# A change to a kernel

A Trainium2 kernel in raw Bass for eight cores. Each change is traced through the code before it is run; then its result is given, and at the end why.

## The inputs

From the reference program:

~~~python
D_MODEL = 1024
BATCH = 1
SEQ = 512
DEPTH = 1
MEM_LEN = 256
EPS = 1e-6
M_HEADS = 4
M_INNER = 2 * D_MODEL
M_HD = M_INNER // M_HEADS
M_CONV = 4
M_CHUNK = 128
A_HEADS = 8
A_QK = D_MODEL // 16
A_V = 2 * A_QK
A_WIDTH = A_HEADS * A_V
Q_BLOCK = 128
X_HEADS = 4
X_HD = D_MODEL // X_HEADS
X_WIDTH = X_HEADS * X_HD
REL_BUCKETS = 32
REL_MAX_DIST = 128
D_FF = 2816
N_BRANCH = 3
IN_SIZES = [M_INNER, M_INNER, M_HEADS, M_HEADS,
            A_HEADS * 2 * A_QK, A_HEADS * 2 * A_QK, A_WIDTH,
            X_WIDTH, N_BRANCH * D_MODEL]
IN_WIDTH = sum(IN_SIZES)
IN_SPLITS = [int(s) for s in np.cumsum(IN_SIZES)[:-1]]
kernel_name = 'hybrid_mlstm_diffattn_xattn_block'
~~~

The reference program's inputs, by name, type and shape, before any split over the cores:

~~~text
x: float32 [1, 512, 1024]
mem: float32 [1, 256, 1024]
positions: int32 [512]
rel_bias: float32 [32, 8]
ffn1_norm: float32 [1, 1024]
ffn1_w_gu: float32 [1, 1024, 5632]
ffn1_w_down: float32 [1, 2816, 1024]
mix_norm: float32 [1, 1024]
mem_norm: float32 [1, 1024]
w_in: float32 [1, 1024, 11272]
b_if: float32 [1, 8]
b_gate: float32 [1, 3072]
m_conv_w: float32 [1, 4, 2048]
m_conv_b: float32 [1, 2048]
m_wq: float32 [1, 4, 512, 512]
m_wk: float32 [1, 4, 512, 512]
m_wv: float32 [1, 4, 512, 512]
m_head_norm: float32 [1, 2048]
a_lam_q1: float32 [1, 64]
a_lam_k1: float32 [1, 64]
a_lam_q2: float32 [1, 64]
a_lam_k2: float32 [1, 64]
a_head_norm: float32 [1, 1024]
w_mem_kv: float32 [1, 1024, 2048]
w_branch_m: float32 [1, 2048, 1024]
w_branch_a: float32 [1, 1024, 1024]
w_branch_x: float32 [1, 1024, 1024]
w_out: float32 [1, 1024, 1024]
ffn2_norm: float32 [1, 1024]
ffn2_w_gu: float32 [1, 1024, 5632]
ffn2_w_down: float32 [1, 2816, 1024]
final_norm: float32 [1024]
~~~

## The kernel

This version passes the check below. Parts that the changes do not touch are left out, as marked.

~~~python
from contextlib import ExitStack
import numpy as np
import concourse.bass as bass
from concourse import mybir
F32 = mybir.dt.float32
F32R = mybir.dt.float32r
BF16 = mybir.dt.bfloat16
I32 = mybir.dt.int32
ALU = mybir.AluOpType
ACT = mybir.ActivationFunctionType
AX = mybir.AxisListType
CORES = 8
P = 128
S = 512
Q = S // CORES
OWN = slice(S - Q, S)
D = 1024
KD = D // P
# ... lines 19 to 21 left out
COLS = 256
# ... lines 23 to 26 left out
M_HEADS = 4
M_INNER = 2 * D
M_HD = M_INNER // M_HEADS
MK = M_HD // P
XM = M_HEADS * MK
# ... lines 32 to 34 left out
X_HD = D // X_HEADS
# ... lines 36 to 38 left out
A_SCALE = A_QK ** -0.5
X_SCALE = X_HD ** -0.5
HIDE = -1e30
KEYS4 = S // 4
QSTEP = 16
BSTEPS = Q // QSTEP
HALF = D // 2
C_XM, C_O, C_IF = 0, M_INNER, 2 * M_INNER
C_QA = C_IF + 2 * M_HEADS
C_KA, C_VA, C_QX, C_G = C_QA + D, C_QA + 2 * D, C_QA + 3 * D, C_QA + 4 * D
F_ROW = 32
GU = F // COLS
PARTS = ((0, 4), (4, 8), (8, GU))
LAST = len(PARTS) - 1
MEM_UNITS = (5, 6, 8, 9)
# ... lines 54 to 60 stand in the diff
    if h + 1 < M_HEADS:
        return ("xm", 2 * (h + 1)), ("xm", 2 * (h + 1) + 1)
    return (("ka", 0), ("ka", 1)) if h + 1 == M_HEADS else (("ka", 2), ("ka", 3))
def next_fill(h):
    return fill_blocks(h + 1)[0] if h + 1 < M_HEADS else ("ka", 2)
def fill_shape(name):
    return name, f"w_{name[0]}", name[1], KD, COLS, True
def side_blocks(h):
    if h == QA_HEAD:
        return [(("qa", c), "w_qa", c, 2, D, False) for c in range(4)]
    return [(("g", GATE[h], c), "w_g", 4 * GATE[h] + c, 2, D, False) for c in range(4)]
def weight_blocks():
    order = []
    def split(name, tensor, index, kts=KD, cols=COLS):
# ... lines 75 to 80 stand in the diff
            split(("up1", i), "gu1", GU + i)
            if i + 1 < GU:
                split(("gate1", i + 1), "gu1", i + 1)
        for c in range(4):
            split(("down1", p, c), f"down1_{p}", c, 2 * (hi - lo))
    split(("if", 0), "w_if", 0, KD, P)
    order.append(fill_shape(("xm", 0)))
    for c in range(4):
        plain(("qx", c), "w_qx", c, 2, D)
    order.append(fill_shape(("xm", 1)))
    for h in range(X_HEADS):
        plain(("xk", h), "w_xk", h, 2, D)
    for h in range(M_HEADS):
        if h:
            plain(("wv", h - 1), "wv", h - 1, MK, M_HD)
        f0, f1 = fill_blocks(h)
        order.append(fill_shape(f0))
# ... lines 98 to 123 stand in the diff
    for i in range(GU + 2):
        if i < GU:
            for kh in range(2):
                plain(("gu2", i, kh), "gu2", 2 * i + kh, 4, 2 * COLS)
        if i >= 2:
            plain(("down2", i - 2), "down2", i - 2, 2, D)
    return order
BLOCKS = weight_blocks()
NUMBER = {b[0]: n for n, b in enumerate(BLOCKS)}
SPLIT = [n for n, b in enumerate(BLOCKS) if b[5]]
SPLIT_NO = {n: i for i, n in enumerate(SPLIT)}
HALVED = [b[0] for b in BLOCKS if b[0][0] in ("down1", "xm", "ka")]
HALF_NO = {name: i for i, name in enumerate(HALVED)}
def hi_slots():
    held = [-1] * HI_SLOTS
    out = []
    for i, n in enumerate(SPLIT):
        later = i - SPLIT_NO[NUMBER[("if", 0)]] - 1
        slot = (later % HI_SLOTS) if later < 0 else later % HI_LATER
        out.append((slot, held[slot]))
        held[slot] = n
    return out
# ... lines 146 to 152 stand in the diff
    held = [-1 if gate is None else NUMBER[gate] for _, gate in SLOTS]
    loads = [0] * len(SLOTS)
    out = []
    for n in range(len(BLOCKS)):
        slot = min((s for s in range(len(SLOTS)) if held[s] < n), key=lambda s: held[s])
        loads[slot] += 1 if n else 0
        out.append((slot, loads[slot], held[slot]))
        held[slot] = n
    return out
RING = ring()
TURNS = ["qx"] + [f"x{_h}" for _h in range(X_HEADS)]
for _h in range(M_HEADS):
    TURNS += [f"q{_h}"] + ([f"y{_h - 1}"] if _h else []) + [f"k{_h}"] + ([] if _h else ["yx"]) + (["qa"] if _h == QA_HEAD else []) + [f"p{_h}"]
TURNS += [f"y{M_HEADS - 1}"]
TURN = {n: i for i, n in enumerate(TURNS)}
ROWS = [n for n in TURNS if n[0] != "y" or n == "yx"]
ROW = {n: i for i, n in enumerate(ROWS)}
# ... lines 170 to 181 left out
def build_in(nc, t, ctx):
# ... lines 183 to 185 left out
    def at(name, kb, shape, dtype=F32):
        return nc.alloc_sbuf_tensor_at(name, shape, dtype, offset=base + int(kb * KB))
# ... lines 188 to 204 left out
    smalls = at("smalls", 116.5, [P, 64])
# ... lines 206 to 226 left out
    xo = at("xo", 200, [P, HALF])
    h_own = at("h_own", 202, [P, KD, Q])
    mem_tok = at("mem_tok", 120, [P, MT, D])
# ... lines 230 to 233 left out
    g_sig = at("g_sig", 0, [P, 3, HALF])
    ym = at("ym", 6, [P, XM, Q])
    q_x = at("q_x", 10, [P, KD, Q])
    yx = at("yx", 12, [P, KD, Q])
# ... lines 238 to 255 left out
    tok = [at(f"tok{i}", 96 + 2 * i, [P, HALF]) for i in range(2)]
    q_f = at("q_f", 100, [P, MK, Q])
    qk_f = at("qk_f", 101, [P, MK, Q])
    s_w = at("s_w", 102, [P, NT, Q])
    s_row = at("s_row", 110.5, [P, COLS])
    pv_f = at("pv_f", 103, [P, MK, Q])
    qa_bd = at("qa_bd", 104, [P, A_HEADS, P])
    o_f = at("o_f", 108, [P, COLS])
    y_t = at("y_t", 109, [P, COLS])
    junk = at("junk", 110, [P, COLS], BF16)
    ka = [at(f"ka{i}", 48 + 2 * i, [P, S]) for i in range(A_HEADS)]
    x_tok = at("x_tok", 64, [P, NT, D])
    bias_sb = [at(f"bias_sb{i}", 80 + 2 * i, [P, S]) for i in range(4)]
# ... lines 269 to 279 stand in the diff
    act2 = [at(f"act2_{i}", 110.5 + 0.5 * i, [P, P]) for i in range(2)]
    fin_gain = at("fin_gain", 14, [P, HALF])
    y_out = at("y_out", 0, [P, HALF])
    w_raw = [at(f"w_raw{i}", kb, [P, 2048]) for i, (kb, _) in enumerate(SLOTS)]
    w_lo = [at(f"w_lo{i}", kb, [P, 2048], F32R) for i, (kb, _) in enumerate(SLOTS)]
    w_hi = [at(f"w_hi{i}", 176 + 8 * i, [P, 2048], F32R) for i in range(HI_SLOTS)]
    ident = cst[:, C_IDENT:C_IDENT + P]
    ident_r = at("ident_r", 207, [P, P], F32R)
    fold = cst[:, C_FOLD:C_FOLD + P]
    stack = cst[:, C_FOLD:C_FOLD + Q]
    mask = cst[:, C_MASK:C_MASK + Q]
    bias_dram = nc.dram_tensor("bias_dram", [A_HEADS * 4, Q, KEYS4], F32, kind="Internal").ap()
    pair = [ctx.enter_context(nc.psum_tensor(f"pair{i}", [P, 2, S], F32)) for i in range(4)]
    def bank(b):
        return pair[b // 2][:, b % 2, :]
# ... lines 295 to 330 left out
    tok_made, y_tok_made, tok_turned, fm_made = sem("tok_made"), sem("y_tok_made"), sem("tok_turned"), sem("fm_made")
    xm_made, tap_made, conv_made, silu_made = sem("xm_made"), sem("tap_made"), sem("conv_made"), sem("silu_made")
    o_made, bg_loaded, g_added, g_sig_made = sem("o_made"), sem("bg_loaded"), sem("g_added"), sem("g_sig_made")
# ... lines 334 to 344 left out
    bm_used, bx_used = sem("bm_used"), sem("bx_used")
# ... lines 346 to 352 left out
    def done(engine, name):
        engine.wait_ge(block_done, NUMBER[name] + 1)
    def tile_done(engine, name, j):
        if j == 0:
            engine.wait_ge(half_done, HALF_NO[name] + 1)
        else:
            done(engine, name)
    @block.sync
    def _(sp):
# ... lines 362 to 368 left out
        for n, (name, tensor, index, kts, cols, _) in enumerate(BLOCKS):
# ... lines 370 to 374 left out
            sp.dma_start(w_raw[slot][:, 0:kts * cols].rearrange("p (k c) -> p k c", c=cols), t[tensor][index])\
# ... lines 376 to 378 left out
        for half in range(2):
# ... lines 380 to 383 left out
    def _(pool):
# ... lines 385 to 401 left out
        for half in range(2):
            pool.dma_start(g_sig[half_rows(half), :, :].rearrange("q b c -> q (b c)"),
                           t["b_gate"][half:half + 1, :].to_broadcast([Q, 3 * HALF])).then_inc(bg_loaded, 16)
        done(pool, ("xv", 3))
# ... lines 406 to 415 left out
        for half in range(2):
            pool.dma_start(fin_gain[half_rows(half), :], t["fin_gain"][half:half + 1, :].to_broadcast([Q, HALF]))\
# ... lines 418 to 421 left out
    def _(act):
        a = nc.scalar
        chain = [0]
        def link(ins):
            chain[0] += 1
            ins.then_inc(chain_a, 1)
            act.wait_ge(chain_a, chain[0])
        def hi(n):
# ... lines 430 to 438 left out
        def ahead(name):
            hi(SPLIT[SPLIT_NO[NUMBER[name]] + AHEAD])
        def hi_of(name):
            hi(NUMBER[name])
        def ln_table():
            link(a.activation(smalls[:, 49:50], eps_c[:, 0:1], ACT.Ln))
        def rsqrt_mean(count, out, ln, src, n):
            ln_table()
            act.wait_ge(norm_summed, count)
            link(a.activation(ln, src, ACT.Ln, bias=eps_c[:, 0:1], scale=1.0 / n))
            a.activation(out, ln, ACT.Exp, scale=-0.5).then_inc(root_made, 1)
        act.wait_ge(consts_made, 3)
        a.activation(smalls[:, 48:49], eps_c[:, 0:1], ACT.Square)
        act.wait_ge(gains_loaded, 16)
        def x_hi(k):
# ... lines 454 to 456 left out
            a.activation(h_hl[:, 0, k, :], xT[:, k, :], ACT.Copy, scale=pcol("ffn1_norm", k)).then_inc(x_hi_made, 1)
# ... lines 458 to 466 left out
        hi(1)
        for g in range(4):
            a.activation(sq[:, 2 * g:2 * g + 2, :], xT[:, 2 * g:2 * g + 2, :], ACT.Square).then_inc(sq_made, 1)
        rsqrt_mean(ROOT["ffn1"], rinv[:, :], lnv[:, :], bank(4), D)
# ... lines 471 to 475 left out
        def mem_rows(n):
            act.wait_ge(mem_turned, n + 1)
            a.activation(mem_tok[:, n // 2, n % 2 * HALF:(n % 2 + 1) * HALF], bank(6), ACT.Copy).then_inc(mem_tok_made, 1)
# ... lines 479 to 483 left out
        for p, (lo, hi_) in enumerate(PARTS):
            for i in range(lo, hi_):
# ... lines 486 to 491 left out
                a.activation(act_hl[:, 0, 2 * (i - lo):2 * (i - lo) + 2, :], act_f[:, :, :], ACT.Copy)\
                    .then_inc(act_hi_made, 1)
                if i == 1:
                    act.wait_ge(mem_loaded, 16)
                    a.activation(mem_sq[:, :, :], mem_f[:, :, :], ACT.Square).then_inc(mem_sq_made, 1)
                if i == 2:
                    rsqrt_mean(ROOT["mem"], mem_rinv, lnv[:, 0:MEM], bank(5)[:, 0:MEM], D)
                if i in MEM_UNITS:
                    mem_rows(MEM_UNITS.index(i))
# ... lines 501 to 504 left out
            for m in range(KD):
                if m % 2 == 0:
                    ahead(("down1", p, m // 2))
                if p == LAST:
                    act.wait_ge(x_added, p * KD + m + 1)
                    a.activation(h_hl[:, 0, m, :], xT[:, m, :], ACT.Copy, scale=pcol("mix_norm", m)).then_inc(h_hi_made, 1)
                    if m >= 3:
                        act.wait_ge(mix_sq_added, m - 2)
                    a.activation(sqb[m % 2][:, :] if m else sq_sum[:, :], xT[:, m, :], ACT.Square)\
                        .then_inc(mix_sq_made, 1)
        act.wait_ge(bias_stored, 64 * BSTEPS)
        rsqrt_mean(ROOT["mix"], mix_rinv[:, :], lnv[:, :], bank(2), D)
        act.wait_ge(xo_turned, 1)
        a.activation(xo[:, :], bank(6), ACT.Copy).then_inc(xo_made, 1)
        def rows(name, src):
            i = ROW[name]
            if i >= 2:
                act.wait_ge(tok_turned, TURN[ROWS[i - 2]] + 1)
            a.activation(tok[i % 2][:, 0:src.shape[1]], src, ACT.Copy).then_inc(tok_made, 1)
        def tap3(x):
            h, e = divmod(x, MK)
            act.wait_ge(xm_made, x + 1)
            a.activation(xc[h % 2][:, e, :], xm_f[h % 2][:, e, 3:3 + S], ACT.Identity, bias=pcol("m_conv_b", x),
                         scale=pcol("m_conv_w", 16 * 3 + x)).then_inc(tap_made, 1)
# ... lines 529 to 543 left out
        link(a.activation(g_a[:, :], g_a[:, :], ACT.Exp, scale=-1.0))
# ... lines 545 to 547 left out
        done(act, ("qx", 3))
# ... lines 549 to 554 left out
        for h in range(2):
            done(act, ("xk", h))
# ... lines 557 to 559 left out
        for h in range(2, X_HEADS):
            done(act, ("xk", h))
# ... lines 562 to 566 left out
        def x_exps():
            act.wait_ge(x_max, 1)
            for p in range(2):
                ins = a.activation(p_x[:, p, :], bank(3)[:, p * MEM:(p + 1) * MEM], ACT.Exp,
                                   bias=smalls[:, 18 + p:19 + p], scale=X_SCALE, accum_out=smalls[:, 20 + p:21 + p])
            ins.then_inc(x_exp, 1)
        def x_turns():
            act.wait_ge(x_turned, 1)
            a.activation(x_T[:, :, :, :].rearrange("p a b c -> p (a b c)"), bank(3), ACT.Copy).then_inc(x_T_made, 1)
        def pm_copy(n):
            act.wait_ge(pm_summed, n + 1)
            a.activation(pm[n // 2][:, n % 2 * 2:n % 2 * 2 + 2, :],
                         bank(2 + n % 2).rearrange("p (k c) -> p k c", k=2), ACT.Copy).then_inc(pm_made, 1)
# ... lines 580 to 586 stand in the diff
            link(a.activation(smalls[:, 41:42], bank(7)[:, 386:387], ACT.Ln, bias=eps_c[:, 0:1], scale=1.0 / M_HD))
            a.activation(smalls[:, 42:43], smalls[:, 41:42], ACT.Exp, scale=-0.5).then_inc(rms_made, 1)
        for h in range(M_HEADS):
            f0, f1 = fill_blocks(h)
            more = h + 1 < M_HEADS
            x0 = MK * (h + 1)
            def after_tile(f, j):
                if more:
                    tap3(x0 + 2 * f + j)
            if h:
                act.wait_ge(pv_ready, h)
                rows(f"p{h - 1}", bank(6)[:, COLS:])
            after_tile(0, 0)
# ... lines 600 to 608 left out
            done(act, ("wq", h))
# ... lines 610 to 612 left out
            done(act, ("o", h, 1))
            if h:
                act.wait_ge(y_tok_made, h)
            a.activation(o_f[:, :], bank(4)[:, 0:COLS], ACT.Sigmoid).then_inc(o_made, 1)
            if h == 0:
                x_turns()
                for n in range(4):
                    pm_copy(n)
            token_major(h, 0)
            done(act, ("wk", h))
            rows(f"k{h}", bank(5)[:, 0:COLS])
            token_major(h, 1)
            if h == 0:
                done(act, ("xv", 3))
                rows("yx", bank(3))
            hi_of(f1)
            token_major(h, 2)
            if h == QA_HEAD:
                done(act, ("qa", 3))
                rows("qa", bank(4))
            else:
                act.wait_ge(g_added, GATE[h] + 1)
                a.activation(g_sig[:, GATE[h], :], g_sig[:, GATE[h], :], ACT.Sigmoid).then_inc(g_sig_made, 1)
            hi_of(next_fill(h))
            after_tile(1, 0)
            token_major(h, 3)
            act.wait_ge(scored, h + 1)
            a.activation(s_row[:, :], bank(6)[:, 0:COLS], ACT.Copy).then_inc(s_row_made, 1)
            if more:
                silu(x0 + 2)
            after_tile(1, 1)
            if more:
                silu(x0 + 3)
        def exps(e):
            act.wait_ge(a_shifted, e + 1)
            a.activation(probs[e % 2][:, :], probs[e % 2][:, :], ACT.Exp, bias=smalls[:, 8 + e % 2:9 + e % 2],
                         scale=A_SCALE, accum_out=smalls[:, 10 + e % 2:11 + e % 2]).then_inc(a_exp, 1)
        def x_tok_copy(i):
            act.wait_ge(xt2_summed, i + 1)
            st, c = divmod(i, 2)
            a.activation(x_tok[:, st, c * HALF:(c + 1) * HALF], bank(2 - i % 2 * 2), ACT.Copy,
                         scale=r_tok[:, st:st + 1]).then_inc(xt2_made, 1)
# ... lines 655 to 659 left out
        def a_rms(half):
            done(act, ("va", 2 * half + 1))
            sq2, ln2 = smalls[:, 24 + 2 * half:26 + 2 * half], smalls[:, 56 + 2 * half:58 + 2 * half]
            for j in range(2):
                ins = a.activation(junk[:, j * P:(j + 1) * P], bank(4 + half)[:, j * P:(j + 1) * P], ACT.Square,
# ... lines 665 to 667 left out
            link(a.activation(ln2, sq2, ACT.Ln, bias=eps_c[:, 0:1], scale=1.0 / P))
            a.activation(smalls[:, 28 + 2 * half:30 + 2 * half], ln2, ACT.Exp, scale=-0.5).then_inc(a_r_made, 1)
# ... lines 670 to 693 left out
        def mg_copy(n):
            act.wait_ge(mg_turned, n + 1)
            a.activation(mg[:, 4 * n:4 * n + 4, :], turned(6 + n), ACT.Copy).then_inc(mg_made, 1)
        def rms(first, out):
            for n in range(2):
                act.wait_ge(x2_made, first + n + 1)
                a.activation(m_t[:, quarter(n)], xo[:, quarter(n)], ACT.Square,
# ... lines 701 to 703 left out
            link(a.activation(smalls[:, 45:46], bank(7)[:, 386:387], ACT.Ln, bias=eps_c[:, 0:1], scale=1.0 / D))
            a.activation(out, smalls[:, 45:46], ACT.Exp, scale=-0.5).then_inc(root_made, 1)
# ... lines 706 to 712 left out
        for i in range(GU + 1):
            if i < GU:
                done(act, ("gu2", i, 1))
                if i >= 2:
                    act.wait_ge(act2_made, i - 1)
                a.activation(gs2[i % 2][:, :], bank(i % 2)[:, 0:P], ACT.Silu, scale=smalls[:, 46:47])\
# ... lines 719 to 723 left out
    def _(dve):
        v = nc.vector
        chain = [0]
        def link(ins):
            chain[0] += 1
            ins.then_inc(chain_d, 1)
            dve.wait_ge(chain_d, chain[0])
        def lo(n):
# ... lines 732 to 737 left out
        def ahead(name):
            lo(SPLIT[SPLIT_NO[NUMBER[name]] + AHEAD])
        def lo_of(name):
            lo(NUMBER[name])
        def cols_bc(cols, tiles):
            return cols.unsqueeze(2).to_broadcast([P, tiles, Q])
        def positions():
# ... lines 745 to 755 left out
            v.scalar_tensor_tensor(out=pos_r[:, :], in0=pos_hf[:, :], scalar=65536.0, in1=pos_lf[:, :], op0=ALU.mult,
                                   op1=ALU.add).then_inc(pos_made, 1)
# ... lines 758 to 797 left out
        def scale_gate(i):
            done(dve, ("gate1", i))
# ... lines 800 to 808 left out
        lo(1)
        for g in range(1, 4):
            dve.wait_ge(sq_made, g + 1)
            link(v.tensor_tensor(sq[:, 0:2, :], sq[:, 0:2, :], sq[:, 2 * g:2 * g + 2, :], ALU.add))
        v.tensor_tensor(sq[:, 0, :], sq[:, 0, :], sq[:, 1, :], ALU.add).then_inc(sq_added, 1)
# ... lines 814 to 817 left out
        def add_square(m):
# ... lines 819 to 821 left out
            v.tensor_tensor(sq_sum[:, :], sq_sum[:, :], sqb[m % 2][:, :], ALU.add).then_inc(mix_sq_added, 1)
        for p, (first, last) in enumerate(PARTS):
            for i in range(first, last):
# ... lines 825 to 831 left out
                done(dve, ("up1", i))
# ... lines 833 to 839 left out
                if i == 1:
                    dve.wait_ge(mem_sq_made, 1)
                    for n in (4, 2, 1):
                        ins = v.tensor_tensor(mem_sq[:, 0:n, :], mem_sq[:, 0:n, :], mem_sq[:, n:2 * n, :], ALU.add)
# ... lines 844 to 856 left out
            for m in range(KD):
# ... lines 858 to 860 left out
                v.scalar_tensor_tensor(out=xT[:, m, :], in0=bank(4 + m % 4), scalar=0.5, in1=xT[:, m, :],
                                       op0=ALU.mult, op1=ALU.add).then_inc(x_added, 1)
# ... lines 863 to 872 left out
        link(v.tensor_scalar(g_pen[:, :], valid[0:M_HEADS, :], -1.0, -HIDE, ALU.add, ALU.mult))
# ... lines 874 to 884 left out
        def taps(x):
            h, e = divmod(x, MK)
            dve.wait_ge(tap_made, x + 1)
            for tap in range(3):
                ins = v.scalar_tensor_tensor(out=xc[h % 2][:, e, :], in0=xm_f[h % 2][:, e, tap:tap + S],
                                             scalar=pcol("m_conv_w", 16 * tap + x), in1=xc[h % 2][:, e, :],
                                             op0=ALU.mult, op1=ALU.add)
# ... lines 892 to 894 left out
        def turned_copy(name, dst, b=7, tiles=MK):
            dve.wait_ge(tok_turned, TURN[name] + 1)
            v.tensor_copy(dst, turned(b, tiles)).then_inc(fm_made, 1)
        xm_copy(0)
        done(dve, ("if", 0))
# ... lines 900 to 904 left out
        link(v.scalar_tensor_tensor(out=g_a[:, :], in0=g_f[:, :], scalar=0.0, in1=g_a[:, :], op0=ALU.min,
                                    op1=ALU.subtract))
        link(v.tensor_tensor(g_a[:, :], g_a[:, :], g_val[:, :], ALU.mult))
        link(v.tensor_tensor_scan(g_b[:, :], one_row[:, :], g_a[:, :], 0.0, ALU.mult, ALU.add))
        link(v.tensor_tensor(g_i[:, :], g_i[:, :], g_b[:, :], ALU.subtract))
        link(v.tensor_tensor(g_i[:, :], g_i[:, :], g_pen[:, :], ALU.add))
# ... lines 911 to 931 left out
        for h in range(M_HEADS):
            for st in range(NT):
                src, c = bank(6)[:, h * Q:(h + 1) * Q], tokc[:, st, h:h + 1]
                if st < NT - 1:
                    ins = v.tensor_scalar(wT[:, h, st, :], src, c, None, ALU.add)
                else:
                    ins = v.scalar_tensor_tensor(out=wT[:, h, st, :], in0=src, scalar=c, in1=mask, op0=ALU.add,
                                                 op1=ALU.add)
        ins.then_inc(w_arg, 1)
        link(v.tensor_tensor(smalls[:, 6:7], smalls[:, 3:4], smalls[:, 2:3], ALU.subtract))
        link(v.tensor_scalar(lamc[Q:P, :], smalls[Q:P, 6:7], -LAM_INIT, None, ALU.add))
# ... lines 943 to 953 left out
        def yx_copy():
            dve.wait_ge(tok_turned, TURN["yx"] + 1)
            for p in range(2):
                ins = v.tensor_copy(yx[:, 4 * p:4 * p + 4, :].rearrange("p (a j) q -> p j a q", a=2),
                                    bank(7)[:, p * MEM:(p + 1) * MEM].rearrange("p (j a q) -> p j a q", j=2, a=2))
            ins.then_inc(fm_made, 1)
        def pv_copy(h):
            dve.wait_ge(pv_ready, h + 1)
            den, d = bank(7)[:, 384:385], smalls[:, 38:39]
            link(v.scalar_tensor_tensor(out=d, in0=den, scalar=-1.0, in1=em_c[:, h:h + 1], op0=ALU.mult, op1=ALU.max))
            link(v.tensor_tensor(d, den, d, ALU.max))
            v.reciprocal(smalls[:, 36:37], d).then_inc(den_made, 1)
            turned_copy(f"p{h}", pv_f[:, :, :])
        def y_tok(h):
            dve.wait_ge(o_made, h + 1)
# ... lines 969 to 975 stand in the diff
            v.tensor_tensor(ym[:, MK * h:MK * (h + 1), :], turned(7), cols_bc(pcol("m_head_norm", MK * h, MK), MK),
                            ALU.mult).then_inc(fm_made, 1)
        def qa_copy():
            dve.wait_ge(zeros_made, 1)
            dve.wait_ge(tok_turned, TURN["qa"] + 1)
            for half in range(2):
                r = half_rows(half)
                ins = v.tensor_copy(qa_bd[r, :, r], turned(7, A_HEADS)[r])
            ins.then_inc(fm_made, 1)
        def ka_copy(e):
            tile_done(dve, ("ka", e // 2), e % 2)
            v.tensor_tensor(ka[e][:, :], bank(e % 2), mix_rinv[:, :], ALU.mult).then_inc(ka_made, 1)
        for h in range(M_HEADS):
# ... lines 989 to 1016 left out
            if h != QA_HEAD:
                if h == 0:
                    dve.wait_ge(bg_loaded, 32)
                b = GATE[h]
                done(dve, ("g", b, 3))
                v.tensor_tensor(g_sig[:, b, :], bank(4), g_sig[:, b, :], ALU.add).then_inc(g_added, 1)
# ... lines 1023 to 1027 left out
                taps(x0 + 2)
            else:
                ka_copy(2)
            dve.wait_ge(s_turned, h + 1)
            if h == 0:
                dve.wait_ge(w_made, 1)
            for half in range(2):
                st = slice(2 * half, 2 * half + 2)
                keys = bank(6)[:, COLS:].rearrange("p (j a q) -> p a j q", a=2, q=Q)[:, half]
                ins = v.scalar_tensor_tensor(out=s_w[:, st, :], in0=keys, scalar=M_SCALE, in1=wT[:, h, st, :],
                                             op0=ALU.mult, op1=ALU.mult)
            ins.then_inc(sw_made, 1)
            if more:
                xm_copy(x0 + 3)
# ... lines 1042 to 1047 stand in the diff
            if e >= 2:
                dve.wait_ge(a_turned, e - 1)
            top = smalls[:, 12 + e % 2:13 + e % 2]
            link(v.tensor_tensor_reduce(probs[e % 2][:, :], bank(4 + e % 2), bias_sb[e % 4][:, :], 1.0, HIDE * 10,
                                        ALU.add, ALU.max, top))
            v.tensor_scalar(smalls[:, 8 + e % 2:9 + e % 2], top, -A_SCALE, None, ALU.mult).then_inc(a_shifted, 1)
        def mix(e):
            dve.wait_ge(a_exp, e + 1)
            r = smalls[:, 14 + e % 2:15 + e % 2]
            link(v.reciprocal(r, smalls[:, 10 + e % 2:11 + e % 2]))
            link(v.tensor_tensor(r, r, lamc[:, :], ALU.mult))
            v.tensor_scalar(probs[e % 2][:, :], probs[e % 2][:, :], r, None, ALU.mult).then_inc(a_mixed, 1)
        def a_sum(e):
            dve.wait_ge(a_turned, e + 1)
            two = bank(6 + e % 2).rearrange("p (k a q) -> p k a q", a=2, q=Q)
            v.tensor_reduce(a_T[e // 4][:, :, e % 4, :], two.rearrange("p k a q -> p k q a"), AX.X, ALU.add)\
                .then_inc(a_T_made, 1)
        def a_norm(half):
            dve.wait_ge(a_r_made, half + 1)
            rr = smalls[:, 28 + 2 * half:30 + 2 * half].unsqueeze(2).to_broadcast([P, 2, P])
            v.tensor_tensor(a_row[half][:, :].rearrange("p (j c) -> p j c", c=P),
                            bank(4 + half)[:, 0:COLS].rearrange("p (j c) -> p j c", c=P), rr, ALU.mult)\
                .then_inc(a_row_made, 1)
# ... lines 1071 to 1082 left out
        mix(0)
        mix(1)
        ka_copy(6)
        y_m(M_HEADS - 1)
        ka_copy(7)
        for e in range(0, A_HEADS, 2):
            if e:
                mix(e)
                mix(e + 1)
            a_sum(e)
            a_sum(e + 1)
            if e + 2 < A_HEADS:
                shift(e + 2)
# ... lines 1096 to 1112 stand in the diff
            v.tensor_tensor(merged[:, c], merged[:, c], m_t[:, c], ALU.add).then_inc(merged_made, 1)
        done(dve, ("out", 3))
        for n in range(2):
            v.tensor_tensor(xo[:, quarter(n)], bank(4)[:, quarter(n)], xo[:, quarter(n)], ALU.add).then_inc(x2_made, 1)
        for n in range(2):
            tiles = slice(4 * n, 4 * n + 4)
            dve.wait_ge(n_turned, n + 1)
            v.tensor_tensor(n_f[:, tiles, :], turned(6 + n), cols_bc(pcol("ffn2_norm", 4 * n, 4), 4), ALU.mult)\
                .then_inc(n_ready, 1)
        dve.wait_ge(root_made, ROOT["ffn2"])
        for i in range(GU):
            dve.wait_ge(g2_silu, i + 1)
            if i >= 2:
# ... lines 1126 to 1128 left out
        done(dve, ("down2", GU - 1))
        dve.wait_ge(x2_made, 2)
        for n in range(2):
            c = quarter(n)
            v.scalar_tensor_tensor(out=xo[:, c], in0=bank(5)[:, c], scalar=0.5, in1=xo[:, c], op0=ALU.mult,
                                   op1=ALU.add).then_inc(x2_made, 1)
# ... lines 1135 to 1140 left out
    def _(pe):
# ... lines 1142 to 1153 left out
        def own(name, out, x, k0=0, first=True, last=True, heads=None):
            n = NUMBER[name]
            kts, cols = BLOCKS[n][3:5]
            slot, loads, _ = RING[n]
            pe.wait_ge(raw_loaded[slot], 16 * loads)
            w = w_raw[slot][:, 0:kts * cols].rearrange("p (k h c) -> p k h c", k=kts, h=2)
            for k in range(kts):
                for half in range(2):
                    tile = x(k0 + k) if heads is None else x[:, k, heads + half, :]
                    ins = mm(out[half_rows(half), :], tile, w[:, k, half, :], start=first and k == 0,
                             stop=last and k == kts - 1, tile_position=(0, half * Q))
            ins.then_inc(block_done, 1)
        def h_tile(k):
            return h_own[:, k, :]
        def turn(name):
            n = TURN[name]
            if name[0] == "y" and name != "yx":
                pe.wait_ge(y_tok_made, int(name[1]) + 1)
                src = y_t
            else:
                if name[0] == "p":
                    pe.wait_ge(den_made, int(name[1]) + 1)
                pe.wait_ge(tok_made, ROW[name] + 1)
                src = tok[ROW[name] % 2]
            if n:
                pe.wait_ge(fm_made, n)
            for j in range(4 if name in ("qx", "qa", "yx") or name[0] == "x" else 2):
# ... lines 1181 to 1255 left out
        for p, (lo, hi) in enumerate(PARTS):
            for i in range(lo, hi):
# ... lines 1258 to 1263 left out
                elif i < BSTEPS:
# ... lines 1265 to 1268 left out
                if i in MEM_UNITS:
                    mem_turn(MEM_UNITS.index(i))
# ... lines 1271 to 1274 left out
            def act_tile(k):
                pe.wait_ge(act_ready, lo + k // 2 + 1)
            for m in range(KD):
# ... lines 1278 to 1282 left out
                elif m == 2:
# ... lines 1284 to 1288 left out
                elif m > 1:
# ... lines 1290 to 1322 left out
        for c in range(4):
            own(("qx", c), bank(3), h_tile, 2 * c, c == 0, c == 3)
# ... lines 1325 to 1327 left out
        def xk_block(h):
            if h == 0:
                pe.wait_ge(fm_made, TURN["qx"] + 1)
            elif h == 1:
                pe.wait_ge(root_made, ROOT["mix"])
            else:
                pe.wait_ge(tok_made, ROW[f"x{h - 2}"] + 1)
            own(("xk", h), bank(3 - h % 2), lambda k: q_x[:, 2 * h + k, :])
# ... lines 1336 to 1357 left out
        def x_scores():
            pe.wait_ge(fm_made, TURN["x3"] + 1)
            pe.wait_ge(tok_made, ROW["x3"] + 1)
# ... lines 1361 to 1391 left out
            w = w_raw[slot][:, :].rearrange("p (k h c) -> p k h c", k=4, h=2)
            for k in range(4):
                for half in range(2):
                    e = 2 * p + half
                    ins = mm(bank(3)[half_rows(half), p * X_HD:(p + 1) * X_HD], pm[k0 // 4][:, k, e * Q:(e + 1) * Q],
                             w[:, k, half, :], start=k0 + k == 0, stop=k0 + k == KD - 1, tile_position=(0, half * Q))
            ins.then_inc(block_done, 1)
        def token_major(h, st):
            n = NT * h + st
            if n:
                pe.wait_ge(xt_made, n)
            for e in range(MK):
                ins = nc.tensor.transpose(bank(2)[:, e * P:(e + 1) * P],
# ... lines 1405 to 1417 stand in the diff
                    xm_tile(MK * (h + 1) + 2 * f + j, late)
                else:
                    ka_tile(2 * f + j, late)
            fill_tile(0, 0, lambda: turn(f"p{h - 1}" if h else "x2"))
            if h:
                head_num(h - 1)
            else:
                turn("x3")
            fill_tile(0, 1)
            if h:
                head_fold(h - 1)
            else:
                x_scores()
            pe.wait_ge(silu_made, MK * (h + 1))
            if h == 0:
                pe.wait_ge(w_arg, 1)
            own(("wq", h), bank(5)[:, 0:COLS], lambda k: xc[h % 2][:, k, OWN])
            if h and h - 1 != QA_HEAD:
                pe.wait_ge(g_sig_made, h)
            own(("o", h, 0), bank(4)[:, 0:COLS], h_tile, 0, True, False)
            if h == 0:
                x_turn()
            turn(f"q{h}")
            own(("o", h, 1), bank(4)[:, 0:COLS], h_tile, 4, False, True)
            if h == 0:
# ... lines 1443 to 1448 stand in the diff
            if h:
                turn(f"y{h - 1}")
            token_major(h, 1)
# ... lines 1452 to 1457 stand in the diff
                    turn(f"k{h}")
                    token_major(h, 2)
# ... lines 1460 to 1465 stand in the diff
            for k in range(MK):
                for half in range(2):
                    ins = mm(bank(6)[half_rows(half), 0:COLS], qk_f[:, k, :],
                             xc[h % 2][:, k, half * COLS:(half + 1) * COLS], start=k == 0, stop=k == MK - 1,
                             tile_position=(0, half * Q))
            ins.then_inc(scored, 1)
            def turn_scores():
                pe.wait_ge(s_row_made, h + 1)
                for j in range(2):
                    ins = nc.tensor.transpose(bank(6)[:, COLS + j * P:COLS + (j + 1) * P], s_row[:, j * P:(j + 1) * P],
# ... lines 1476 to 1481 stand in the diff
            for st in range(NT):
                x_rows = xm_tok[:, st, :].rearrange("p (j a c) -> p a j c", a=2, c=P)
                for half in range(2):
                    mm(pv[half_rows(half), :, :], s_w[:, st, :], x_rows[:, half], start=st == 0, stop=st == NT - 1,
                       tile_position=(0, half * Q))
            for st in range(NT):
                for half in range(2):
                    ins = mm(bank(7)[half_rows(half), 384:385], s_w[:, st, :], ones[:, 0:1], start=st == 0,
                             stop=st == NT - 1, tile_position=(0, half * Q))
            ins.then_inc(pv_ready, 1)
        def scores(e):
            pe.wait_ge(ka_made, e + 1)
            if e == 0:
                pe.wait_ge(fm_made, TURN["qa"] + 1)
                pe.wait_ge(g_sig_made, 3)
# ... lines 1497 to 1499 left out
        def turn_probs(e):
# ... lines 1501 to 1503 left out
            elif e == 1:
                pe.wait_ge(fm_made, TURN[f"y{M_HEADS - 1}"] + 1)
# ... lines 1506 to 1508 left out
        def turn_x(i):
            st, c = divmod(i, 2)
            if i >= 2:
                pe.wait_ge(xt2_made, i - 1)
            elif i == 1:
                pe.wait_ge(ka_made, 7)
            for j in range(4):
                for part in range(2):
                    ins = mm(bank(2 - i % 2 * 2)[:, j * P:(j + 1) * P],
                             h_hl[:, part, 4 * c + j, st * P:(st + 1) * P], ident_r[:, :], start=part == 0, stop=part == 1)
            ins.then_inc(xt2_summed, 1)
        def mix_x(n):
            half, p = divmod(n, 4)
            pe.wait_ge(a_T_made, 4 * half + 4)
            pe.wait_ge(ka_made, A_HEADS)
            pe.wait_ge(xt2_made, 8)
            if n >= 2:
                pe.wait_ge(xa_made, n - 1)
            for j in range(2):
                k = 2 * p + j
                for st in range(NT):
                    ins = mm(bank(1 - n % 2)[:, j * COLS:(j + 1) * COLS], x_tok[:, st, k * P:(k + 1) * P],
                             a_T[half][:, st, :, :].rearrange("p h q -> p (h q)"), start=st == 0, stop=st == NT - 1)
            ins.then_inc(xa_summed, 1)
        def va_block(half, j):
            pe.wait_ge(xa_made, 4 * half + 4)
            pe.wait_ge(a_shifted, 7 + half)
            own(("va", 2 * half + j), bank(4 + half)[:, j * P:(j + 1) * P], xa[half], heads=2 * j)
        def turn_heads(half):
            pe.wait_ge(a_row_made, half + 1)
            pe.wait_ge(a_T_made, A_HEADS)
# ... lines 1540 to 1553 stand in the diff
        head_fold(M_HEADS - 1)
        scores(0)
# ... lines 1556 to 1605 stand in the diff
        def turn_rows(b, src, n):
            for j in range(2):
                c = n * COLS + j * P
                ins = nc.tensor.transpose(bank(b)[:, j * P:(j + 1) * P], src[:, c:c + P], ident)
            return ins
        for n in range(2):
            pe.wait_ge(merged_made, n + 1)
            turn_rows(6 + n, merged, n).then_inc(mg_turned, 1)
        for c in range(4):
            if c % 2 == 0:
                pe.wait_ge(mg_made, c // 2 + 1)
            own(("out", c), bank(4), lambda k: mg[:, k, :], 2 * c, c == 0, c == 3)
        for n in range(2):
# ... lines 1619 to 1630 left out
        for i in range(GU + 2):
            if i < GU:
                if i >= 2:
                    pe.wait_ge(act2_made, i - 1)
                for kh in range(2):
                    if i == 0:
                        pe.wait_ge(n_ready, kh + 1)
                    own(("gu2", i, kh), bank(i % 2)[:, 0:2 * P], lambda k: n_f[:, k, :], 4 * kh, kh == 0, kh == 1)
# ... lines 1639 to 1642 left out
            if i >= 2:
                pe.wait_ge(act2_ready, i - 1)
                own(("down2", i - 2), bank(5), lambda k: act2_T[:, k, :], 2 * (i - 2), i == 2, i == GU + 1)
# ... lines 1646 to 1665 left out
def constants():
    slot, q = np.arange(P)[:, None], np.arange(Q)[None, :]
    eye, own = np.eye(P, dtype=np.float32), np.eye(Q, dtype=np.float32)
    hidden = np.where(slot <= P - Q + q, 0.0, HIDE).astype(np.float32)
    return np.concatenate([eye, np.tile(own, (2, 2)), hidden], axis=1)
def layer_arrays(a):
    w_in = a["w_in"]
    gates = np.zeros((D, P), np.float32)
    gates[:, 0:M_HEADS] = w_in[:, C_IF:C_IF + M_HEADS]
    gates[:, F_ROW:F_ROW + M_HEADS] = w_in[:, C_IF + M_HEADS:C_QA]
    gu2 = a["ffn2_w_gu"].reshape(D, 2, GU, 2, P).transpose(0, 2, 3, 1, 4).reshape(D, GU, 2 * COLS)
    w_o = w_in[:, C_O:C_IF].reshape(D, M_HEADS, M_HD)
    w_g = w_in[:, C_G:].reshape(D, 3, D)
    out = {
        "gu1": column_blocks(a["ffn1_w_gu"], COLS),
        "gu2": np.concatenate([own_blocks(gu2[:, i], 4) for i in range(GU)]),
        "w_xk": np.concatenate([own_blocks(halved(w.T), 2) for w in np.split(a["w_mem_kv"][:, 0:D], X_HEADS, axis=1)]),
        "w_xv": np.concatenate([own_blocks(w, 4) for w in np.split(a["w_mem_kv"][:, D:], 2, axis=1)]),
# ... lines 1684 to 1688 left out
        "w_va": np.concatenate([own_blocks(w, KD) for w in np.split(w_in[:, C_VA:C_QX], 4, axis=1)]),
        "w_qx": own_blocks(halved(w_in[:, C_QX:C_G]), 2),
        "wq": head_blocks(a["m_wq"]), "wk": head_blocks(a["m_wk"].transpose(0, 2, 1)), "wv": head_blocks(a["m_wv"]),
        "w_bm": own_blocks(halved(a["w_branch_m"]), 2), "w_ba": own_blocks(halved(a["w_branch_a"]), 2),
# ... lines 1693 to 1697 left out
    for p, (lo, hi) in enumerate(PARTS):
        out[f"down1_{p}"] = column_blocks(a["ffn1_w_down"][lo * COLS:hi * COLS], COLS)
    out["par"] = np.concatenate([a[name].reshape(-1, P).T for name in PAR], axis=1)
    out["cst"] = constants()
    out["b_gate"] = halved(a["b_gate"].reshape(3, D)).reshape(3, 2, HALF).transpose(1, 0, 2).reshape(2, 3 * HALF)
    out["fin_gain"] = halved(a["final_norm"].reshape(1, D)).reshape(2, HALF)
# ... lines 1704 to 1706 left out
    before = np.concatenate([rb[0:1], rb[:-1]])
# ... lines 1708 to 1716 left out
def kernel(**inputs):
# ... lines 1718 to 1729 left out
    t["out"] = nc.dram_tensor("out", (Q, D), F32, kind="ExternalOutput").ap()
    build(nc, t)
    r = _run(nc, [{f"in_{n}": x for n, x in m.items()} for m in maps], core_ids=list(range(CORES)))
    rows = [r.results[core]["out"] for core in range(CORES)]
    return np.concatenate(rows).reshape(1, S, D)
~~~

## The check

Each version is built for the chip and then run in the instruction-level simulator with its race detector on. The run must end, and the outputs must be finite and agree with the reference within bounds. A version can fail by a data race, a semaphore race, a deadlock, NaN or inf, wrong values, a read of memory that it has not written, or a refusal by the build. The simulator fills memory that was never written with NaN and refuses most reads of bytes that still belong to an earlier tile. The race detector takes semaphore waits and drains, with what follows from them, as order. Queue order serves between TensorE's matmuls and transposes, except in the row-tile case below; on another engine it does not order a compute instruction's write after an earlier compute instruction's read, whatever the distance. It also counts as data races, when nothing orders them, two engines on one PSUM bank and 32-partition quadrant, reads included; two matmuls from different row tiles of one tiling mode into one bank and quadrant; and two Pool instructions in which different Q7 cores both read or both write the same 16 partitions, the cores being counted from each operand's start partition. A wait on an engine's compute instruction covers its earlier compute instructions. Most reads of SBUF or PSUM bytes last written under another tensor's name are refused, padding included.

## Change 1, to the kernel above

~~~diff
--- before.py
+++ after.py
@@ -54,7 +54,11 @@
 X_PARTS = ((0, 1), (1, 2), (2, 4), (4, 6), (6, 8))
 AHEAD = 2
 QA_HEAD = 2
-GATE = {0: 0, 1: 1, 3: 2}
+GATE = {0: 2, 1: 0, 3: 1}
+BRANCH = {1: [("bx", c) for c in range(4)], 2: [("bm", 0), None, ("bm", 1)], 3: [("bm", m) for m in range(2, 6)]}
+def branch_at(h, place):
+    names = BRANCH.get(h, [])
+    return names[place] if place < len(names) else None
 HI_SLOTS, HI_LATER = 3, 2
 ROOT = {name: i + 1 for i, name in enumerate(("ffn1", "mem", "mix", "ffn2", "final"))}
 def fill_blocks(h):
@@ -75,6 +79,10 @@
         order.append((name, tensor, index, kts, cols, True))
     def plain(name, tensor, index, kts, cols):
         order.append((name, tensor, index, kts, cols, False))
+    def branch(h, place):
+        name = branch_at(h, place)
+        if name:
+            plain(name, f"w_{name[0]}", name[1], 2, D)
     split(("gate1", 0), "gu1", 0)
     for p, (lo, hi) in enumerate(PARTS):
         for i in range(lo, hi):
@@ -98,26 +106,26 @@
         plain(("wq", h), "wq", h, MK, M_HD)
         for c in range(2):
             plain(("o", h, c), "w_o", 2 * h + c, 4, M_HD)
+        branch(h, 0)
         plain(("wk", h), "wk", h, MK, M_HD)
+        branch(h, 1)
         if h == 0:
             for c in range(4):
                 plain(("xv", c), "w_xv", c, 4, 2 * X_HD)
         order.extend(side_blocks(h))
+        branch(h, 2)
         order.append(fill_shape(f1))
+        branch(h, 3)
     plain(("wv", M_HEADS - 1), "wv", M_HEADS - 1, MK, M_HD)
     for name in fill_blocks(M_HEADS):
         order.append(fill_shape(name))
     def values(half):
         for c in (2 * half, 2 * half + 1):
             plain(("va", c), "w_va", c, KD, COLS)
-    def branch(name, lo, hi):
-        for c in range(lo, hi):
-            plain((name, c), f"w_{name}", c, 2, D)
-    branch("bm", 0, 5)
     values(0)
-    branch("bm", 5, 8)
     values(1)
-    branch("bx", 0, 4)
+    for m in (6, 7):
+        plain(("bm", m), "w_bm", m, 2, D)
     for name in ("ba", "out"):
         for c in range(4):
             plain((name, c), f"w_{name}", c, 2, D)
@@ -146,7 +154,7 @@
 HI = hi_slots()
 SLOTS = ([(144 + 8 * i, None) for i in range(4)] + [(136, ("up1", 3)), (192, ("if", 0))]
          + [(128, ("wq", 0)), (120, ("wk", 0))] + [(176 + 8 * i, ("ka", 3)) for i in range(2)]
-         + [(16 + 8 * i, ("bm", 1)) for i in range(4)]
+         + [(16 + 8 * i, ("va", 0)) for i in range(4)]
          + [(80, ("va", 0)), (88, ("va", 0)), (48, ("va", 1)), (64, ("va", 2)), (72, ("va", 2)), (96, ("va", 2)),
             (56, ("va", 3))])
 def ring():
@@ -269,11 +277,11 @@
     probs = [at(f"probs{i}", 88 + 2 * i, [P, S]) for i in range(2)]
     a_T = [at(f"a_T{i}", 92 + 4 * i, [P, NT, 4, Q]) for i in range(2)]
     xa = [at(f"xa{i}", 48 + 8 * i, [P, KD, 4, Q]) for i in range(2)]
-    a_row = [at(f"a_row{i}", 10 + i, [P, COLS]) for i in range(2)]
+    a_row = [at(f"a_row{i}", 12 + i, [P, COLS]) for i in range(2)]
     ya = at("ya", 108, [P, A_HEADS, Q])
-    merged = at("merged", 6, [P, HALF])
+    merged = at("merged", 10, [P, HALF])
     m_t = at("m_t", 8, [P, HALF])
-    mg = at("mg", 10, [P, KD, Q])
+    mg = at("mg", 6, [P, KD, Q])
     n_f = at("n_f", 12, [P, KD, Q])
     act2_T = at("act2_T", 104, [P, KF, Q])
     gs2 = [at(f"gs2_{i}", 109.5 + 0.5 * i, [P, P]) for i in range(2)]
@@ -580,7 +588,7 @@
         def head_sq(h):
             done(act, ("wv", h))
             act.wait_ge(den_made, h + 1)
-            a.activation(junk[:, :], bank(3)[:, 0:COLS], ACT.Square, scale=smalls[:, 36:37],
+            a.activation(junk[:, :], bank(6)[:, 0:COLS], ACT.Square, scale=smalls[:, 36:37],
                          accum_out=smalls[:, 40:41]).then_inc(y_sq_made, 1)
         def head_rms(h):
             act.wait_ge(y_folded, h + 1)
@@ -969,7 +977,7 @@
             dve.wait_ge(rms_made, h + 1)
             rr = smalls[:, 37:38]
             link(v.tensor_tensor(rr, smalls[:, 36:37], smalls[:, 42:43], ALU.mult))
-            v.scalar_tensor_tensor(out=y_t[:, :], in0=bank(3)[:, 0:COLS], scalar=rr, in1=o_f[:, :], op0=ALU.mult,
+            v.scalar_tensor_tensor(out=y_t[:, :], in0=bank(6)[:, 0:COLS], scalar=rr, in1=o_f[:, :], op0=ALU.mult,
                                    op1=ALU.mult).then_inc(y_tok_made, 1)
         def y_m(h):
             dve.wait_ge(tok_turned, TURN[f"y{h}"] + 1)
@@ -1042,6 +1050,10 @@
                 taps(x0 + 3)
             else:
                 ka_copy(3)
+            if h == 1:
+                dve.wait_ge(g_sig_made, 1)
+                done(dve, ("bx", 3))
+                v.tensor_tensor(merged[:, :], bank(3), g_sig[:, 2, :], ALU.mult).then_inc(bx_used, 1)
         def shift(e):
             dve.wait_ge(a_scored, e + 1)
             dve.wait_ge(bias_loaded[e % 4], 32 * (e // 4 + 1))
@@ -1096,17 +1108,15 @@
                 shift(e + 3)
         a_norm(0)
         ya_copy(0)
+        a_norm(1)
         dve.wait_ge(g_sig_made, 3)
         done(dve, ("bm", 7))
-        v.tensor_tensor(merged[:, :], bank(3), g_sig[:, 0, :], ALU.mult).then_inc(bm_used, 1)
-        a_norm(1)
+        link(v.tensor_tensor(m_t[:, :], bank(3), g_sig[:, 0, :], ALU.mult))
+        dve.wait_ge(bx_used, 1)
+        v.tensor_tensor(merged[:, :], merged[:, :], m_t[:, :], ALU.add).then_inc(bm_used, 1)
         ya_copy(1)
-        done(dve, ("bx", 3))
-        link(v.tensor_tensor(m_t[:, :], bank(2), g_sig[:, 2, :], ALU.mult))
+        done(dve, ("ba", 3))
         dve.wait_ge(bm_used, 1)
-        v.tensor_tensor(merged[:, :], merged[:, :], m_t[:, :], ALU.add).then_inc(bx_used, 1)
-        done(dve, ("ba", 3))
-        dve.wait_ge(bx_used, 1)
         for n in range(2):
             c = quarter(n)
             link(v.tensor_tensor(m_t[:, c], bank(1)[:, c], g_sig[:, 1, c], ALU.mult))
@@ -1405,13 +1415,26 @@
                                           xm_f[h % 2][:, e, 3 + st * P:3 + (st + 1) * P], ident)
             ins.then_inc(xt_turned, 1)
         def head_num(h):
-            if h == 0:
-                pe.wait_ge(tok_made, ROW["yx"] + 1)
             pe.wait_ge(fm_made, TURN[f"p{h}"] + 1)
-            own(("wv", h), bank(3)[:, 0:COLS], lambda k: pv_f[:, k, :])
+            own(("wv", h), bank(6)[:, 0:COLS], lambda k: pv_f[:, k, :])
         def head_fold(h):
             pe.wait_ge(y_sq_made, h + 1)
             mm(bank(7)[:, 386:387], fold, smalls[:, 40:41], start=True, stop=True).then_inc(y_folded, 1)
+        def branch(h, place):
+            name = branch_at(h, place)
+            if name and name[0] == "bx":
+                c = name[1]
+                if c == 0:
+                    pe.wait_ge(fm_made, TURN["yx"] + 1)
+                own(name, bank(3), lambda k: yx[:, k, :], 2 * c, c == 0, c == 3)
+            elif name:
+                bm_block(name[1])
+        def bm_block(m):
+            if m == 0:
+                pe.wait_ge(bx_used, 1)
+            if m % 2 == 0:
+                pe.wait_ge(fm_made, TURN[f"y{m // 2}"] + 1)
+            own(("bm", m), bank(3), lambda k: ym[:, k, :], 2 * m, m == 0, m == 7)
         for h in range(M_HEADS):
             def fill_tile(f, j, late=None):
                 if h + 1 < M_HEADS:
@@ -1443,6 +1466,7 @@
                 for n in range(4):
                     pm_sum(n)
                 pe.wait_ge(pm_made, 3)
+            branch(h, 0)
             token_major(h, 0)
             pe.wait_ge(fm_made, TURN[f"q{h}"] + 1)
             own(("wk", h), bank(5)[:, 0:COLS], lambda k: q_f[:, k, :])
@@ -1452,6 +1476,7 @@
             if h == 0:
                 for c in range(4):
                     xv_block(c)
+            branch(h, 1)
             pe.wait_ge(o_made, h + 1)
             for c, b in enumerate(side_blocks(h)):
                 if c == 2:
@@ -1460,6 +1485,7 @@
                 if c == 3 and h == 0:
                     turn("yx")
                 own(b[0], bank(4), h_tile, 2 * c, c == 0, c == 3)
+            branch(h, 2)
             fill_tile(1, 0, (lambda: turn("qa")) if h == QA_HEAD else None)
             token_major(h, 3)
             pe.wait_ge(fm_made, TURN[f"k{h}"] + 1)
@@ -1476,6 +1502,7 @@
                                               ident)
                 ins.then_inc(s_turned, 1)
             fill_tile(1, 1, turn_scores)
+            branch(h, 3)
             pe.wait_ge(sw_made, h + 1)
             pe.wait_ge(xt_made, NT * (h + 1))
             pv = bank(6)[:, COLS:].rearrange("p (j c) -> p j c", c=P)
@@ -1540,14 +1567,6 @@
             for j in range(2):
                 ins = nc.tensor.transpose(bank(6 + half)[:, j * P:(j + 1) * P], a_row[half][:, j * P:(j + 1) * P], ident)
             ins.then_inc(ya_turned, 1)
-        def bm_block(m):
-            if m == 0:
-                pe.wait_ge(y_tok_made, M_HEADS)
-            elif m == 6:
-                pe.wait_ge(fm_made, TURN[f"y{M_HEADS - 1}"] + 1)
-            own(("bm", m), bank(3), lambda k: ym[:, k, :], 2 * m, m == 0, m == 7)
-        def bx_block(c):
-            own(("bx", c), bank(2), lambda k: yx[:, k, :], 2 * c, c == 0, c == 3)
         ka_tile(4, lambda: turn(f"p{M_HEADS - 1}"))
         head_num(M_HEADS - 1)
         ka_tile(5)
@@ -1556,50 +1575,42 @@
         scores(1)
         ka_tile(6)
         turn(f"y{M_HEADS - 1}")
+        turn_x(0)
         ka_tile(7)
         turn_probs(0)
         turn_probs(1)
         scores(2)
         scores(3)
-        for i in range(4):
+        for i in range(1, 8):
             turn_x(i)
-        bm_block(0)
         turn_probs(2)
         turn_probs(3)
         scores(4)
         scores(5)
-        for i in range(4, 8):
-            turn_x(i)
-        bm_block(1)
         mix_x(0)
+        mix_x(1)
         turn_probs(4)
         turn_probs(5)
         scores(6)
         scores(7)
-        mix_x(1)
-        bm_block(2)
         mix_x(2)
-        bm_block(3)
+        mix_x(3)
         turn_probs(6)
         turn_probs(7)
-        mix_x(3)
-        bm_block(4)
         mix_x(4)
         va_block(0, 0)
         va_block(0, 1)
         mix_x(5)
-        bm_block(5)
         mix_x(6)
+        mix_x(7)
+        turn_heads(0)
         bm_block(6)
-        turn_heads(0)
-        mix_x(7)
-        bm_block(7)
         va_block(1, 0)
         va_block(1, 1)
+        bm_block(7)
         for c in range(4):
-            bx_block(c)
-        turn_heads(1)
-        for c in range(4):
+            if c == 2:
+                turn_heads(1)
             if c % 2 == 0:
                 pe.wait_ge(ya_made, c // 2 + 1)
             own(("ba", c), bank(1), lambda k: ya[:, k, :], 2 * c, c == 0, c == 3)
~~~

### Trace

1. The hunks, in order.
- `GATE` becomes {0: 2, 1: 0, 3: 1}. New `BRANCH` and `branch_at` are added.
- `weight_blocks`: bx 0-3 move into head 1, bm 0-1 into head 2, bm 2-5 into head 3. bm 6-7 follow va 0-3.
- `SLOTS`: four slots at 16-48 KiB are gated by ("va", 0) instead of ("bm", 1).
- SBUF: `a_row` moves to 12 and 13, `merged` to 10, `mg` to 6.
- `head_sq` and `y_tok` read bank 6 instead of bank 3.
- DVE gains the bx product at h == 1 (`merged`, `bx_used`). The tail now does bm, then adds.
- PE: `head_num` writes bank 6 and drops a `tok_made` wait. `branch` and a new `bm_block` are added, with four `branch(h, place)` calls. The old `bm_block` and `bx_block` are removed.
- PE tail: the order of `turn_x`, `mix_x`, bm, va and `turn_heads` changes.

2. Block order in the heads.
- The list puts place 0 after `o`, place 1 after `wk`, place 2 after the side blocks and place 3 after f1.
- PE calls `branch(h, 0)` after `("o", h, 1)`, then 1 after `wk` (and the xv blocks at h = 0, where `BRANCH` is empty). It calls 2 after the side blocks and 3 after `fill_tile(1, 1, ...)`. The orders agree.
- Head 2 gives bm 0, None, bm 1; place 3 has index 3 against length 3, so it gives None.
- Head 3 gives bm 2, 3, 4, 5. The counts hold through the heads.

3. Turns needed by bm.
- bm 0 at h = 2 waits `fm_made` for y0, which was turned in head 1.
- bm 2 at h = 3 place 0 needs y1, turned in head 2.
- bm 4 at place 2 needs y2, and `turn("y2")` runs earlier in head 3, before `token_major(3, 1)`.
- bm 6 in the tail needs y3, turned after `ka_tile(6)`. None of these waits is for a later PE instruction, so this closes.

4. Is bank 3 free for bx at h = 1?
- Its last reader in head 0 is ACT's `rows("yx", bank(3))`.
- bx 0 waits `fm_made` >= TURN["yx"] + 1. That copy follows the PE turn of yx, which itself waits `tok_made` for yx, so ACT has read the bank. The dropped wait in `head_num` is not needed for bank 6.
- bm 0 waits `bx_used` >= 1, after DVE has read bank 3. Closed.

5. Bank 6 for the wv product.
- `head_num(h)` waits `fm_made` for p{h}. That turn needed `tok_made`, so ACT's copy of `bank(6)[:, COLS:]` is over.
- The next scores write bank 6 after `turn(f"y{h - 1}")`, which waits `y_tok_made`, so DVE's read has ended. ACT's square came before `y_sq_made`, on which the fold waited.
- In the tail, `turn_probs(0)` comes after `turn("y3")`. Closed.

6. SBUF moves.
- `merged` occupies 10-12 and `q_x` occupied 10-14. `q_x` was last read by the xk blocks in head 0's lead-in, and `merged` is written only after bx 3 is done.
- `yx` is at 12-16. It is read by bx and ends before `a_row` at 12-14.
- `ym` is at 6-10. `m_t` (8-10) is written after `done(dve, ("bm", 7))`, and `mg` (6-8) later still. These are ordered through `block_done`.

7. The gate order. Which lines use `GATE`? Side blocks use it as a weight index: head 0 now loads w_g blocks 8-11. DVE does `b = GATE[h]`, `done(dve, ("g", b, 3))` and adds into `g_sig[:, b, :]`, then `.then_inc(g_added, 1)`. As indices these agree, since name and slice both carry b. `GATE` is also used in a wait on ACT: `act.wait_ge(g_added, GATE[h] + 1)`. There it stands for a count.
- Old: h = 0, 1, 3 gave waits of 1, 2, 3, equal to the increments made by then.
- New: h = 0 waits for 3, h = 1 for 1, h = 3 for 2.

8. Can `g_added` reach 3 while ACT is in head 0? The only printed increment is DVE's, one per head with h != QA_HEAD, so the third comes in DVE's head 3. DVE in head 0 brings it to 1. It then does `taps(x0 + 2)` among left-out lines, and `dve.wait_ge(s_turned, h + 1)`, that is `s_turned` >= 1.
- `s_turned` is incremented by PE's `turn_scores`, which waits `s_row_made` >= 1.
- `s_row_made` is incremented by ACT's copy `a.activation(s_row[:, :], bank(6)[:, 0:COLS], ...)`. It stands after the `g_added` wait in the same head, past `token_major(h, 3)`.
- ACT waits on DVE's head 3, DVE on PE, and PE on ACT. DVE stops with `g_added` = 1 at the most. The cycle holds on every schedule, and the diff does not touch that ACT line.

9. The new DVE product at h == 1 waits `g_sig_made` >= 1 for slice 2. Head 0 is indeed the one that makes slice 2, so the intent of the reordering is consistent there. ACT never gets to make it.

10. Tail order. The list is va 0, va 1, va 2, va 3, bm 6, bm 7. PE runs va 0, va 1, bm 6, va 2, va 3, bm 7.
- With N = NUMBER[("va", 0)], `done(act, ("va", 3))` waits N + 4. This is reached after va 0, va 1, bm 6 and va 2.
- ACT's `a_rms(1)` may then read bank 5 while va 3 is still writing it. This is a possible bank race, but it lies far past head 0.

11. Forecast. Two faults stand. The count wait from the permuted `GATE` stops ACT, DVE and PE in head 0 on every schedule. The va/bm order mismatch could race in the tail but would never be reached. Operands of the new DVE and PE instructions look legal: each DVE product takes one PSUM input, and `merged` and `m_t` share a start partition. So a hang is expected first.

Verdict before the run: it deadlocks (chance of passing: 2 in 100).

### Result

The version deadlocked.

~~~text
DeadlockException: Deadlock detected!
simulate(): machine quiescent with 33 timeline(s) still parked — deadlock:
  core 0 I-1787: parked on SemWait { wait: SyncWait { sync_type: semaphore, id: 127, ant_name: Some("hi_made"), wait_mode: sem_ge_imm, wait_value: Some(40), wait_reg: None }, receive_overhead_ns: 7 }
  core 0 I-351: parked on SemWait { wait: SyncWait { sync_type: semaphore, id: 129, ant_name: Some("block_done"), wait_mode: sem_ge_imm, wait_value: Some(59), wait_reg: None }, receive_overhead_ns: 0 }
  core 0 I-4507: parked on SemWait { wait: SyncWait { sync_type: semaphore, id: 202, ant_name: Some("s_row_made"), wait_mode: sem_ge_imm, wait_value: Some(1), wait_reg: None }, receive_overhead_ns: 29 }
[cut]
~~~

## Trying a fix

Steps 7 and 8 found it: s_row_made 1 and hi_made 40, for ("xm", 4), both need ACT lines after its g_added wait for 3; block_done 59, for ("xm", 3), stays out too. The list is cut. Step 10's order slip is also mended.

~~~diff
--- before.py
+++ after.py
@@ -640,5 +640,5 @@
                 rows("qa", bank(4))
             else:
-                act.wait_ge(g_added, GATE[h] + 1)
+                act.wait_ge(g_added, h + 1 if h < QA_HEAD else h)
                 a.activation(g_sig[:, GATE[h], :], g_sig[:, GATE[h], :], ACT.Sigmoid).then_inc(g_sig_made, 1)
             hi_of(next_fill(h))
@@ -1605,7 +1605,7 @@
         mix_x(7)
         turn_heads(0)
-        bm_block(6)
         va_block(1, 0)
         va_block(1, 1)
+        bm_block(6)
         bm_block(7)
         for c in range(4):
~~~

The wait now asks for 1, 2 and 3 in heads 0, 1 and 3, which equals DVE's additions, and the weight slices keep their new order. PE consumes va 2 and va 3 before bm 6 and bm 7, as listed, so block_done names the right block. The risk is ACT's left-out tail order: turn_x(4) to turn_x(7) now precede turn_probs(2), and an old order of copies and exponentials there could deadlock or race. Chance of passing: 72 in 100.

The patched version passed the check.

The run confirms that both hunks together pass; neither was tested alone, and the patched version was not run on a chip. The patch cures the deadlock, and PE now takes the tail blocks in list order. It gives up the change's place for `bm_block(6)`, between `turn_heads(0)` and va 2. The ACT tail risk in the forecast, a guess at left-out lines, did not appear.

## Why change 1 failed

A `wait_ge` for a count above 0 is met only by increments that can occur before it. The rule comes from the code. In the kernel before the change, the order {0: 0, 1: 1, 3: 2} made slice index and count equal, and that alone protected `act.wait_ge(g_added, GATE[h] + 1)`. A chip would hang too; the Trainium skill's page on hangs lists an unsatisfiable set of semaphore waits as a cause.

The trace in hindsight. Step 8 decided it. Its verdict holds, but it places DVE's stop too late. `taps(x0 + 2)`, before the `s_turned` wait, needs `tap_made` from ACT's `tap3(x0 + 2)`, which stands after the gate wait. DVE may stop even earlier, on ACT's split of ("xm", 4). Either way DVE waits on ACT directly, and the deadlock stays.

Step 6 is false in two sizes: `q_x` and `yx` are [P, 8, 64] in 4-byte elements, 2 KiB each, so they occupy 10-12 and 12-14, not 10-14 and 12-16. Its conclusion does not depend on that.

The second fault, step 10's order mismatch, was never reached, and no run tested it alone. The patched version does not have it: PE runs va 0, va 1, va 2, va 3, bm 6, bm 7, as the list does. Step 10 named only the early read of bank 5. `block_done` as a block number could also free va 3's weight slot early, but the loader's wait is left out.

The patched version keeps the bank 6 and SBUF moves, and the check accepts them.

To carry over. When a change permutes an index table, find every use of the table and check whether any semaphore wait derives its count from it, recounting the increments that can precede that wait.
